# A change to a kernel

A Trainium2 kernel in Tile. Each change is traced through the code before it is run; then its result is given, and at the end why.

## The inputs

From the reference program:

~~~python
D_MODEL = 1024
BATCH = 1
SEQ = 1024
DEPTH = 2
N_MIXERS = 2
CONV_EXPAND = 2
CONV_WIDTH = D_MODEL * CONV_EXPAND
CONV_K = 3
HEAD_DIM = 64
HEADS_PER_GROUP = D_MODEL // HEAD_DIM
DILATED_GROUPS = ((128, 1), (512, 4), (2048, 16))
N_GROUPS = len(DILATED_GROUPS)
ATTN_WIDTH = HEADS_PER_GROUP * HEAD_DIM
QKV_COLS = N_GROUPS * 3 * ATTN_WIDTH
BLOCK = 128
N_BUCKETS = 32
MAX_DISTANCE = 2048
EPS = 1e-6
N_CONV_LAYERS = (DEPTH + 1) // 2
N_ATTN_LAYERS = DEPTH // 2
kernel_name = "hybrid_shortconv_dilated_attn_trunk"
_drawn_inputs = setup_inputs
def setup_inputs(seed: int = 0) -> dict:
    key = jax.random.key(seed)
    ks = jax.random.split(key, 12)
    f32 = jnp.float32
    nc, na = N_CONV_LAYERS, N_ATTN_LAYERS
    x = jax.random.normal(ks[0], (BATCH, SEQ, D_MODEL), f32)
    conv_norm = 1.0 + 0.1 * jax.random.normal(ks[1], (nc, D_MODEL), f32)
    conv_w_in = jax.random.normal(ks[2], (nc, D_MODEL, 4 * CONV_WIDTH), f32) * D_MODEL ** -0.5
    conv_w = jax.random.normal(ks[3], (nc, CONV_K, CONV_WIDTH), f32) * CONV_K ** -0.5
    conv_w_out = jax.random.normal(ks[4], (nc, CONV_WIDTH, D_MODEL), f32) * CONV_WIDTH ** -0.5
    attn_norm = 1.0 + 0.1 * jax.random.normal(ks[5], (na, D_MODEL), f32)
    attn_w_in = jax.random.normal(ks[6], (na, D_MODEL, QKV_COLS + ATTN_WIDTH), f32) * D_MODEL ** -0.5
    attn_q_gain = 1.0 + 0.1 * jax.random.normal(ks[7], (na, N_GROUPS, HEAD_DIM), f32)
    attn_k_gain = 1.0 + 0.1 * jax.random.normal(ks[8], (na, N_GROUPS, HEAD_DIM), f32)
    attn_w_out = jax.random.normal(ks[9], (na, ATTN_WIDTH, D_MODEL), f32) * ATTN_WIDTH ** -0.5
    rel_bias = 0.5 * jax.random.normal(ks[10], (N_BUCKETS, N_GROUPS * HEADS_PER_GROUP), f32)
    return {"x": x, "conv_norm": conv_norm, "conv_w_in": conv_w_in, "conv_w": conv_w,
            "conv_w_out": conv_w_out, "attn_norm": attn_norm, "attn_w_in": attn_w_in,
            "attn_q_gain": attn_q_gain, "attn_k_gain": attn_k_gain, "attn_w_out": attn_w_out,
            "rel_bias": rel_bias}
def setup_inputs(seed=0):
    import zlib
    import numpy as np
    out = dict(_drawn_inputs(seed))
    spreads = {}
    factors = {'attn_norm': 4.017, 'attn_q_gain': 8.0, 'attn_k_gain': 8.0}
    for name, (base, spread) in spreads.items():
        noise = np.random.default_rng([zlib.crc32(name.encode()), seed]).standard_normal(out[name].shape)
        drawn = base * np.exp(spread * noise) if base else spread * noise
        out[name] = __import__('jax').numpy.asarray(drawn.astype(out[name].dtype))
    for name, factor in factors.items():
        out[name] = (out[name] * factor).astype(out[name].dtype)
    return out
~~~

## The kernel

This version passes the check below. Parts that the changes do not touch are left out, as marked.

~~~python
import math
from contextlib import ExitStack
import numpy as np
import concourse.bass as bass
import concourse.tile as tile
from concourse import mybir
from concourse._compat import with_exitstack
F32 = mybir.dt.float32
F32R = mybir.dt.float32r
I32 = mybir.dt.int32
AF = mybir.ActivationFunctionType
OP = mybir.AluOpType
AX = mybir.AxisListType
PSUM = bass.MemoryType.PSUM
DRAM = bass.MemoryType.DRAM
P = 128
D = 1024
S = 1024
KT = D // P
HALF = 512
E = 2048
NE = E // P
H = 16
HP = H // 2
G = 3
EPS = 1e-6
NEG = -1.0e30
@with_exitstack
def trunk(ctx: ExitStack, tc: tile.TileContext, a, out):
    nc = tc.nc
    consts = ctx.enter_context(tc.tile_pool(name="consts", bufs=1))
    dram = ctx.enter_context(tc.tile_pool(name="dram", bufs=1, space=DRAM))
    pp = ctx.enter_context(tc.tile_pool(name="pp", bufs=3, space=PSUM))
    even = ctx.enter_context(tc.tile_pool(name="even", bufs=1, side="right"))
    nc.gpsimd.memset(even.tile([P, 8], F32, name="even"), 0.0)
    def const(name, shape):
        t = consts.tile(shape, F32, name=name)
        nc.gpsimd.dma_start(t, a[name])
        return t
    def load_w(src, n=1024, parts=1):
        w = {}
        list(load_parts(w, 0, src, parts, n))
        return w[0]
    def load_parts(w, k, src, parts, n=1024):
        lo = wp.tile([P, 1024], F32R, name="wlo", tag="wlo", bufs=3)[:, :n]
        hi = wp.tile([P, 1024], F32R, name="whi", tag="whi", bufs=3)[:, :n]
        raw = wp.tile([P, 1024], F32, name="wraw", tag="wraw", bufs=2)[:, :n]
        w[k] = hi, lo
        for c in range(parts):
            cs = slice(c * n // parts, (c + 1) * n // parts)
            nc.sync.dma_start(raw[:, cs], src[:, cs])
            nc.scalar.activation(hi[:, cs], raw[:, cs], AF.Copy)
            nc.vector.tensor_tensor(lo[:, cs], raw[:, cs], hi[:, cs].bitcast(F32), op=OP.subtract)
            yield
    def rsqrt(pool, src, n, name, y=None):
        if y is None:
            y = pool.tile([P, n], F32, name=name, tag=name)
        t = pool.tile([P, n], F32, name=name + "t", tag=name + "t")
        nc.vector.tensor_scalar(y.bitcast(I32), src.bitcast(I32), -0.5, 1597463007.0, op0=OP.mult, op1=OP.add)
        for _ in range(3):
            nc.vector.tensor_tensor(t, y, y, op=OP.mult)
            nc.vector.scalar_tensor_tensor(t, t, -0.5, src, op0=OP.mult, op1=OP.mult)
            nc.vector.scalar_tensor_tensor(y, t, 1.5, y, op0=OP.add, op1=OP.mult)
        return y
    g1 = consts.tile([P, KT], F32, name="conv_norm")
    nc.sync.dma_start(g1, a["conv_norm"])
    ident = const("ident", [P, P])
    ones = consts.tile([P, 1], F32, name="ones")
    nc.gpsimd.memset(ones, 1.0)
    ms2 = consts.tile([P, 8], F32, name="ms2")
    rtok = consts.tile([P, 8], F32, name="rtok")
    er2 = consts.tile([P, 32], F32, name="er2")
    sqacc = consts.tile([P, S], F32, name="sqacc")
    def mean_square(pool, acc, ps, n, view):
        for j in range(n):
            nc.tensor.matmul(ps[:, j:j + 1], view(acc, j), ones, start=True, stop=True)
    def stats(hf, pool, tmp):
        h4 = slice(4 * hf, 4 * hf + 4)
        ps = pool.tile([P, HALF], F32, name="pp", tag="pp")
        mean_square(tmp, sqacc, ps, 4, lambda t, j: t[:, hf * HALF + j * P:hf * HALF + (j + 1) * P])
        nc.vector.tensor_scalar(ms2[:, h4], ps[:, :4], 1.0 / D, EPS, op0=OP.mult, op1=OP.add)
        rsqrt(tmp, ms2[:, h4], 4, "rt", rtok[:, h4])
    def spread(hf, pool, tmp):
        cs = slice(hf * HALF, hf * HALF + HALF)
        for src in (rtok, ms2):
            pb = pool.tile([P, HALF], F32, name="pp", tag="pp")
# ... lines 87 to 89 left out
            if src is rtok:
                nc.scalar.activation(R1[:, cs], pb, AF.Copy)
            else:
                mt = tmp.tile([P, HALF], F32, name="tmp", tag="tmp", bufs=3 if hf else 1)
# ... lines 94 to 97 left out
    x1d = dram.tile([KT, P, S], F32, name="x1d")
    vecd = dram.tile([G, H, 512], F32, name="vecd")
    sk0 = dram.tile([H, P * 385], F32, name="sk0")
    sk1 = dram.tile([H, P * 385], F32, name="sk1")
    sk2 = dram.tile([H, P * 257], F32, name="sk2")
    yd = dram.tile([HP, P, S], F32, name="yd")
    nld = dram.tile([HP, S, 2, 4], F32, name="nld")
    fd = dram.tile([HP, G, 2, S], F32, name="fd")
    ydc = dram.tile([2, NE, P, HALF], F32, name="ydc")
    with tc.tile_pool(name="wq", bufs=1) as wq, tc.tile_pool(name="sl", bufs=1) as sl, \
            tc.tile_pool(name="rp", bufs=1, side="right") as rp, tc.tile_pool(name="cps", bufs=4, space=PSUM) as cps, \
            tc.tile_pool(name="cst", bufs=1, space=PSUM) as cst:
        R = rp.tile([P, S], F32, name="R")
        R2 = sqacc
        B = {}
        def block(tag):
            return sl.tile([P, 4, 2, HALF], F32R, name=tag, tag=tag)
        def ftile():
            t = cp.tile([P, HALF], F32, name="f", tag="f", bufs=15)
            return t
        def raw_w(src, parts=1):
            t = wq.tile([P, 1024], F32, name="wr", tag="wr", bufs=2)
            for c in range(parts):
                cs = slice(c * 1024 // parts, (c + 1) * 1024 // parts)
                nc.sync.dma_start(t[:, cs], src[:, cs])
            return t
        def split_w(src):
            t = wq.tile([P, 2, HALF], F32R, name="ws", tag="ws", bufs=8)
            nc.scalar.activation(t[:, 0], src, AF.Copy)
            nc.vector.tensor_tensor(t[:, 1], src, t[:, 0].bitcast(F32), op=OP.subtract)
            return t
        def load_x(hf):
            cs = slice(hf * HALF, hf * HALF + HALF)
            for kt in range(KT):
                xt = ftile()
                if kt % 4 == 0:
                    B[kt // 4, hf] = block(("b11", "b21", "b12", "b22")[2 * hf + kt // 4])
                if hf == kt == 0:
                    r0 = raw_w(a["conv_w_in"][0, 0], 2)
                    W[0] = [split_w(r0[:, :HALF])]
                nc.sync.dma_start(xt, a["x"][hf, kt])
                hi, lo = (B[kt // 4, hf][:, kt % 4, i] for i in range(2))
                nc.scalar.activation(hi, xt, AF.Copy, scale=g1[:, kt:kt + 1])
                nc.vector.scalar_tensor_tensor(lo, xt, g1[:, kt:kt + 1], hi.bitcast(F32), op0=OP.mult,
                                               op1=OP.subtract)
                if hf == kt == 0:
                    W[0].append(split_w(r0[:, HALF:]))
                if kt == 0:
                    nc.scalar.activation(sqacc[:, cs], xt, AF.Square)
                else:
                    nc.scalar.activation(xt, xt, AF.Square)
                    nc.gpsimd.tensor_tensor(sqacc[:, cs], sqacc[:, cs], xt, op=OP.add)
        def mixed(T):
            for i in range(4):
                v = {}
                for c in ((0, 0), (0, 1), (1, 1), (1, 0)):
                    v[c] = ftile()
                    nc.gpsimd.tensor_tensor(v[c], B[c][:, i, 0].bitcast(F32), B[c][:, i, 1].bitcast(F32), op=OP.add)
                a11, a12, a22, a21 = (v[c] for c in ((0, 0), (0, 1), (1, 1), (1, 0)))
                nc.vector.tensor_tensor(a11, a12, a11, op=OP.subtract)
                nc.vector.tensor_tensor(a12, a22, a12, op=OP.subtract)
                nc.vector.tensor_tensor(a22, a22, a11, op=OP.subtract)
                nc.vector.tensor_tensor(a21, a21, a22, op=OP.subtract)
                for n, t in ((2, a22), (1, a11), (3, a12), (4, a21)):
                    if i == 0:
                        T[n] = block(("t1", "t2", "t3", "b12")[n - 1])
                    nc.scalar.activation(T[n][:, i, 0], t, AF.Copy)
                    nc.vector.tensor_tensor(T[n][:, i, 1], t, T[n][:, i, 0].bitcast(F32), op=OP.subtract)
                yield
        rts = {}
        def row_stats(hf):
            cs = slice(hf * HALF, hf * HALF + HALF)
            ps = cst.tile([P, HALF], F32, name="st", tag="st")
            mean_square(cp, sqacc, ps, 4, lambda t, j: t[:, hf * HALF + j * P:hf * HALF + (j + 1) * P])
            ms = cp.tile([P, 4], F32, name="ms", tag="ms")
            nc.vector.tensor_scalar(ms, ps[:, :4], 1.0 / D, EPS, op0=OP.mult, op1=OP.add)
            rts[hf] = rsqrt(cp, ms, 4, "rt")
        def row_spread(hf):
            cs = slice(hf * HALF, hf * HALF + HALF)
            rt = rts[hf]
            pb = cst.tile([P, HALF], F32, name="st", tag="st")
            for j in range(4):
                nc.tensor.transpose(pb[:, j * P:(j + 1) * P], rt[:, j:j + 1].to_broadcast([P, P]), ident)
            nc.scalar.activation(R[:, cs], pb, AF.Copy)
            nc.scalar.activation(R2[:, cs], R[:, cs], AF.Square)
        cw = const("conv_w", [P, NE, 3])
        g2 = const("attn_norm", [P, KT])
        def tables(v):
            if v == 0:
                nc.gpsimd.dma_start(rel[:32], a["rel_bias"])
                nc.gpsimd.memset(rel[32:33], NEG)
            oh = ftile()[:33]
            nc.gpsimd.dma_start(oh, a["onehot"][v])
            def use():
                pv = cst.tile([P, HALF], F32, name="st", tag="st")
                nc.tensor.matmul(pv[:H], rel[:, v * H:(v + 1) * H], oh, start=True, stop=True)
                vs = ftile()[:H]
                nc.scalar.activation(vs, pv[:H], AF.Copy)
                nc.gpsimd.dma_start(vecd[v], vs)
            return use
        def skew(v, h0):
            sk, w = ((sk0, 384), (sk1, 384), (sk2, 256))[v]
            nc.gpsimd.dma_start(sk[h0:h0 + 4].rearrange("h (i m) -> i h m", m=w + 1)[:, :, :w],
                                vecd[v, h0:h0 + 4][None, :, :w].to_broadcast([P, 4, w]))
        with tc.tile_pool(name="cp", bufs=2, side="right") as cp, \
                tc.manual_schedule(engines={mybir.EngineType.PE}):
            rel = cp.tile([33, G * H], F32, name="rel", tag="rel", bufs=1)
            VB, US, TS, SZ = {}, {}, {}, {}
            def half(hf):
                return slice(hf * HALF, hf * HALF + HALF)
            def vb_of(e):
                if e not in VB:
                    VB[e] = cp.tile([P, 2 + S], F32, name="vb", tag="vb")
                    nc.gpsimd.memset(VB[e][:, 0:2], 0.0)
                return VB[e]
            def gate_z(e, hf, z):
                nc.scalar.activation(z, z, AF.Silu)
                nc.gpsimd.tensor_tensor(z, z, R[:, half(hf)], op=OP.mult)
                SZ[e, hf] = z
            def taps(e, hf):
                t = ftile()
                o, vb = hf * HALF, VB[e]
                nc.scalar.activation(t, vb[:, o:o + HALF], AF.Copy, scale=cw[:, e, 0:1])
                nc.vector.scalar_tensor_tensor(t, vb[:, o + 1:o + 1 + HALF], cw[:, e, 1:2], t, op0=OP.mult, op1=OP.add)
                nc.vector.scalar_tensor_tensor(t, vb[:, o + 2:o + 2 + HALF], cw[:, e, 2:3], t, op0=OP.mult, op1=OP.add)
                TS[e, hf] = t
            def close(e, hf, b):
                t = TS[e, hf]
                nc.vector.tensor_tensor(t, b, t, op=OP.mult)
                nc.gpsimd.tensor_tensor(t, t, SZ[e, hf], op=OP.mult)
                nc.gpsimd.dma_start(ydc[hf, e], t)
            W = {}
            def products(k, hf, pool=cps):
                ps = pool.tile([P, HALF], F32, name="pp", tag="pp")
                for kt in range(KT):
                    w, b = W[k][kt // 4], B[kt // 4, hf]
                    ws = slice(kt % 4 * P, kt % 4 * P + P)
                    nc.tensor.matmul(ps, w[:, 0, ws], b[:, kt % 4, 0], start=(kt == 0), stop=False)
                    nc.tensor.matmul(ps, w[:, 0, ws], b[:, kt % 4, 1], start=False, stop=False)
                    nc.tensor.matmul(ps, w[:, 1, ws], b[:, kt % 4, 0], start=False, stop=(kt == KT - 1))
                return ps
            def evac(e, k, hf, ps):
                cs = half(hf)
                if k == 0:
                    US[e, hf] = ftile()
                    nc.vector.tensor_tensor(US[e, hf], ps, R2[:, cs], op=OP.mult)
                elif k == 1:
                    nc.vector.tensor_tensor(vb_of(e)[:, 2 + hf * HALF:2 + hf * HALF + HALF], ps, US[e, hf], op=OP.mult)
                elif k == 2:
                    z = ftile()
                    nc.vector.tensor_tensor(z, ps, R[:, cs], op=OP.mult)
                    gate_z(e, hf, z)
                else:
                    taps(e, hf)
                    close(e, hf, ps)
            def plain_w(e, k, parts):
                r = raw_w(a["conv_w_in"][e, k], parts)
                W[k] = [split_w(r[:, :HALF]), split_w(r[:, HALF:])]
            with tc.manual_schedule(engines={mybir.EngineType.Activation}):
                ps = {}
                load_x(0)
                plain_w(0, 1, 2)
                plain_w(0, 2, 2)
                ps[0, 0] = products(0, 0)
                load_x(1)
                ps[1, 0] = products(1, 0)
                ps[2, 0] = products(2, 0)
                ps[0, 1] = products(0, 1)
                row_stats(0)
                ps[1, 1] = products(1, 1, pp)
                row_spread(0)
                ps[2, 1] = products(2, 1, pp)
                for k in range(3):
                    evac(0, k, 0, ps[k, 0])
                plain_w(0, 3, 2)
                row_stats(1)
                ps[3, 0] = products(3, 0)
                row_spread(1)
                for k in range(3):
                    evac(0, k, 1, ps[k, 1])
                evac(0, 3, 0, ps[3, 0])
                evac(0, 3, 1, products(3, 1))
            T = {}
            mix = mixed(T)
            for k in range(4):
                plain_w(1, k, 2)
                for hf in range(2):
                    evac(1, k, hf, products(k, hf))
                next(mix)
            def prepare(e, pr):
                w = {}
                r1, r2 = raw_w(a["conv_w_in"][e, 2 * pr], 2), raw_w(a["conv_w_in"][e, 2 * pr + 1], 2)
                lo_, up_ = slice(0, HALF), slice(HALF, 1024)
                def mix(x, y, op):
                    t = wq.tile([P, HALF], F32, name="sr", tag="sr", bufs=3)
                    nc.gpsimd.tensor_tensor(t, x, y, op=op)
                    return t
                w[1] = split_w(r1[:, lo_])
                yield w
                w[2] = split_w(r1[:, up_])
                yield w
                s1 = mix(r2[:, lo_], r2[:, up_], OP.add)
                s2 = mix(s1, r1[:, lo_], OP.subtract)
                w[6] = split_w(s2)
                yield w
                w[5] = split_w(s1)
                yield w
                s3 = mix(r1[:, lo_], r2[:, lo_], OP.subtract)
                w[7] = split_w(s3)
                yield w
                w[4] = split_w(r2[:, up_])
                yield w
                s4 = mix(r1[:, up_], s2, OP.subtract)
                w[3] = split_w(s4)
                yield w
            def product(ps, w, b, new, end):
                for k in range(4):
                    ws = slice(k * P, k * P + P)
                    nc.tensor.matmul(ps, w[:, 0, ws], b[:, k, 0], start=new and k == 0, stop=False,
                                     skip_group_check=not new)
                    nc.tensor.matmul(ps, w[:, 0, ws], b[:, k, 1], start=False, stop=False, skip_group_check=not new)
                    nc.tensor.matmul(ps, w[:, 1, ws], b[:, k, 0], start=False, stop=end and k == 3,
                                     skip_group_check=not new)
            def copied(ps):
                t = ftile()
                nc.scalar.activation(t, ps, AF.Copy)
                return t
            def added(ps, m):
                nc.vector.tensor_tensor(m, ps, m, op=OP.add)
                return m
            def pair(e, pr, w):
                v = {}
                X = lambda: v["x"]
                def p1():
                    v["x"] = pp.tile([P, HALF], F32, name="pp", tag="pp")
                    product(v["x"], w[1], B[0, 0], True, True)
                    v["m1"] = copied(v["x"])
                def p2():
                    z = cps.tile([P, HALF], F32, name="pp", tag="pp")
                    product(z, w[2], B[1, 0], True, True)
                    c11 = added(z, v["m1"])
                    if pr == 0:
                        nc.gpsimd.tensor_tensor(c11, c11, R2[:, half(0)], op=OP.mult)
                        US[e, 0] = c11
                    else:
                        nc.gpsimd.tensor_tensor(c11, c11, R[:, half(0)], op=OP.mult)
                        gate_z(e, 0, c11)
                def p6():
                    product(v["x"], w[6], T[2], False, True)
                    v["u2"] = copied(v["x"])
                def p5():
                    v["z"] = cps.tile([P, HALF], F32, name="pp", tag="pp")
                    product(v["z"], w[5], T[1], True, True)
                def p7():
                    product(v["x"], w[7], T[3], False, True)
                    v["c22"] = added(v["z"], copied(v["x"]))
                def p4():
                    product(v["x"], w[4], T[4], False, True)
                    if pr == 0:
                        nc.vector.tensor_tensor(vb_of(e)[:, 2:2 + HALF], v["x"], US[e, 0], op=OP.mult)
                        taps(e, 0)
                    else:
                        close(e, 0, v["x"])
                def p3():
                    product(v["z"], w[3], B[1, 1], False, True)
                    c12 = added(v["z"], v["u2"])
                    if pr == 0:
                        nc.gpsimd.tensor_tensor(c12, c12, R2[:, half(1)], op=OP.mult)
                        nc.vector.tensor_tensor(vb_of(e)[:, 2 + HALF:2 + S], v["c22"], c12, op=OP.mult)
                        taps(e, 1)
                    else:
                        nc.gpsimd.tensor_tensor(c12, c12, R[:, half(1)], op=OP.mult)
                        gate_z(e, 1, c12)
                        close(e, 1, v["c22"])
                return {1: p1, 2: p2, 3: p3, 4: p4, 5: p5, 6: p6, 7: p7}
            pairs = [(e, pr) for e in range(2, NE) for pr in range(2)]
            gens = [iter(prepare(*pairs[0]))]
            w = [list(gens[0])[-1]]
            last = None
            for n in range(len(pairs)):
                e, pr = pairs[n]
                if pr == 0:
                    if 3 <= e < 6:
                        use()
                    if 2 <= e < 5:
                        use = tables(e - 2)
                    if e >= 4:
                        skew((e - 4) // 4, 4 * ((e - 4) % 4))
                now = pair(e, pr, w[n])
                nxt = prepare(*pairs[n + 1]) if n + 1 < len(pairs) else iter(())
                for name, who in ((1, now), (2, now), (4, last), (6, now), (5, now), (3, last), (7, now)):
                    if who is not None:
                        who[name]()
                    got = next(nxt, None)
                    if got is not None and len(w) == n + 1:
                        w.append(got)
                last = now
            last[4]()
            last[3]()
    wp = ctx.enter_context(tc.tile_pool(name="wp", bufs=4, reuse_waits="tile"))
    bigp = ctx.enter_context(tc.tile_pool(name="bigp", bufs=1, side="right", reuse_waits="tile"))
    with tc.tile_pool(name="op", bufs=3, reuse_waits="tile") as op, \
            tc.tile_pool(name="x1p", bufs=10, reuse_waits="tile") as x1p, \
            tc.tile_pool(name="yq", bufs=1, reuse_waits="tile") as yq:
        x1t = {}
        h1 = None
        Y = {}
        def halves(hf, kt):
            return Y[hf, kt // 4][:, kt % 4, 0], Y[hf, kt // 4][:, kt % 4, 1]
        def split(hf):
            for kt in range(NE):
                if kt % 4 == 0:
                    Y[hf, kt // 4] = yq.tile([P, 4, 2, HALF], F32R, name="yq", tag=f"yq{kt // 4}")
                hi, lo = halves(hf, kt)
                y = op.tile([P, HALF], F32, name="yr", tag="yr", bufs=4)
                nc.sync.dma_start(y, ydc[hf, kt])
                nc.scalar.activation(hi, y, AF.Copy)
                nc.vector.tensor_tensor(lo, y, hi.bitcast(F32), op=OP.subtract)
        def make_h1(hf, dt):
            cs = slice(hf * HALF, hf * HALF + HALF)
            hi, lo = h1[:, dt, 0, cs], h1[:, dt, 1, cs]
            nc.scalar.activation(hi, x1t[hf, dt], AF.Copy, scale=g2[:, dt:dt + 1])
            nc.vector.scalar_tensor_tensor(lo, x1t[hf, dt], g2[:, dt:dt + 1], hi.bitcast(F32), op0=OP.mult,
                                           op1=OP.subtract)
        for hf in range(2):
            cs = slice(hf * HALF, hf * HALF + HALF)
            split(hf)
            if hf == 1:
                h1 = bigp.tile([P, KT, 2, S], F32R, name="h1", tag="big")
                for dt in range(KT):
                    make_h1(0, dt)
            for dt in range(KT):
                xt = op.tile([P, HALF], F32, name="xr", tag="xr")
                nc.gpsimd.dma_start(xt, a["x"][hf, dt])
                ps = pp.tile([P, HALF], F32, name="pp", tag="pp")
                for c in range(2):
                    whi, wlo = load_w(a["conv_w_out"][dt, c])
                    for k8 in range(8):
                        kt = c * 8 + k8
                        ws = slice(k8 * P, k8 * P + P)
                        hi, lo = halves(hf, kt)
                        nc.tensor.matmul(ps, whi[:, ws], hi, start=(kt == 0), stop=False)
                        nc.tensor.matmul(ps, whi[:, ws], lo, start=False, stop=False)
                        nc.tensor.matmul(ps, wlo[:, ws], hi, start=False, stop=(kt == NE - 1))
                x1 = x1p.tile([P, HALF], F32, name="x1", tag="x1")
                x1t[hf, dt] = x1
                nc.vector.tensor_tensor(x1, ps, xt, op=OP.add)
                nc.gpsimd.dma_start(x1d[dt, :, cs], x1)
                if dt == 0:
                    nc.scalar.activation(sqacc[:, cs], x1, AF.Square)
                else:
                    sq = op.tile([P, HALF], F32, name="sq", tag="sq", bufs=2)
                    nc.scalar.activation(sq, x1, AF.Square)
                    nc.gpsimd.tensor_tensor(sqacc[:, cs], sqacc[:, cs], sq, op=OP.add)
                if hf == 1:
                    make_h1(1, dt)
# ... lines 454 to 459 left out
    with tc.tile_pool(name="opp", bufs=1, space=PSUM) as opp, tc.tile_pool(name="ptp", bufs=2, space=PSUM) as ptp, \
            tc.tile_pool(name="sp", bufs=2, space=PSUM) as sp, \
            tc.tile_pool(name="ap", bufs=2) as ap, tc.tile_pool(name="sm", bufs=2) as sm, \
            tc.manual_schedule(engines={mybir.EngineType.PE}):
        def temp(shape):
            t = ap.tile(shape, F32, name="tmp", tag="tmp", bufs=3)
            return t
        def raw_tile():
            t = ap.tile([P, HALF], F32, name="raw", tag="raw", bufs=4)
            return t
        def qk_tile(dt):
            t = ap.tile([P, S], dt, name="qk", tag="qk", bufs=9)
            return t
        def blk(t, g, b):
            if g == 0:
                return t[:, b * P:(b + 1) * P]
            if g == 1:
                return t.rearrange("p (n s c) -> p c n s", n=2, c=4)[:, b // 2, b % 2]
            return t.rearrange("p (i r) -> p r i", r=8)[:, b]
# ... lines 479 to 481 left out
        def item(load=None):
            it = {"load": load, "thunks": [], "w": None}
            items.append(it)
            return it
        def project(it, load, hfs, done):
            it = item(load) if it is None else it
            def kt_step(hf, kt):
                cs = slice(hf * HALF, hf * HALF + HALF)
                whi, wlo = it["w"]
                if kt == 0:
                    it["ps"] = pp.tile([P, HALF], F32, name="pp", tag="pp")
                ps = it["ps"]
                ws = slice(kt * P, kt * P + P)
                nc.tensor.matmul(ps, whi[:, ws], h1[:, kt, 0, cs], start=(kt == 0), stop=False)
                nc.tensor.matmul(ps, whi[:, ws], h1[:, kt, 1, cs], start=False, stop=False)
                nc.tensor.matmul(ps, wlo[:, ws], h1[:, kt, 0, cs], start=False, stop=(kt == KT - 1))
                if kt == KT - 1:
                    done(hf, ps)
# ... lines 500 to 502 left out
        SZ = {}
        def proj_z(hp):
            def done(hf, ps):
                cs = slice(hf * HALF, hf * HALF + HALF)
                zs = temp([P, HALF])
                nc.vector.tensor_tensor(zs, ps, R1[:, cs], op=OP.mult)
                if hf == 0:
                    SZ[hp] = ap.tile([P, S], F32, name="sz", tag="sz", bufs=1)
                nc.scalar.activation(SZ[hp][:, cs], zs, AF.Silu)
            project(None, lambda: load_w(a["wz"][hp]), (0, 1), done)
        QK = {}
        def proj_qk(hp, g):
            u = {}
            def done(which):
                def f(hf, ps):
                    if "st" not in u:
                        u["st"] = sm.tile([P, 2, 32], F32, name="st", tag="st")
                    raw = raw_tile()
                    u[which, hf] = raw
                    nc.scalar.activation(raw, ps, AF.Copy, scale=gain[:, g, which:which + 1])
                    sq = temp([P, HALF])
                    nc.scalar.activation(sq, ps, AF.Square)
                    nc.vector.tensor_reduce(out=u["st"][:, which, hf * 16:(hf + 1) * 16],
                                            in_=sq.rearrange("p (c q) -> p c q", q=32), op=OP.add, axis=AX.X,
                                            apply_transpose=True)
                return f
            for which in range(2):
                project(None, lambda which=which: load_w(a["wqk"][hp, g, which]), (0, 1), done(which))
            def norm():
                pst = pp.tile([P, HALF], F32, name="pp", tag="pp")
                nc.tensor.matmul(pst[:, :64], swap, u["st"].rearrange("p w c -> p (w c)"), start=True, stop=True)
                ag = sm.tile([P, 2, 32], F32, name="ag", tag="ag")
                nc.vector.scalar_tensor_tensor(ag, pst[:, :64].rearrange("p (w c) -> p w c", w=2), 8.0 / 64,
                                               er2[:, None, :].to_broadcast([P, 2, 32]), op0=OP.mult, op1=OP.add)
                u["ri"] = rsqrt(sm, ag.rearrange("p w c -> p (w c)"), 64, "ri")
                QK[hp, g] = [qk_tile(F32) for _ in range(2)]
            def scale(which, hf):
# ... lines 540 to 547 left out
                o = t[which].rearrange("p (c s) -> p s c", c=c)[:, hf * n:(hf + 1) * n]
                eng = nc.vector if which == 0 else nc.gpsimd
                eng.tensor_tensor(o, raw.rearrange("p (s c) -> p s c", c=c), rb.rearrange("p (s c) -> p s c", c=c),
                                  op=OP.mult)
            return [norm] + [lambda w=w, hf=hf: scale(w, hf) for hf in range(2) for w in range(2)]
        VS = {}
        def proj_v(hp, g):
            vt = []
            def done(hf, ps):
                if hf == 0:
                    vt.append(ap.tile([P, S], F32, name="vt", tag="vt", bufs=1))
                cs = slice(hf * HALF, hf * HALF + HALF)
                nc.vector.tensor_tensor(vt[0][:, cs], ps, R1[:, cs], op=OP.mult)
            project(None, lambda: load_w(a["wv"][hp, g]), (0, 1), done)
            def turn(q):
                if q == 0:
                    VS[hp, g] = ap.tile([P, 8, P], F32, name="V", tag="V", bufs=2)
                pv = pp.tile([P, 4, P], F32, name="pp", tag="pp")
                for i in range(4):
                    nc.tensor.transpose(pv[:, i], blk(vt[0], g, 4 * q + i), ident)
                copy(VS[hp, g][:, 4 * q:4 * q + 4], pv)
            return [lambda q=q: turn(q) for q in range(2)]
        O = {}
        flip = [0]
        def copy(dst, src):
            flip[0] += 1
            if flip[0] % 2:
                nc.vector.tensor_copy(dst, src)
            else:
                nc.scalar.activation(dst, src, AF.Copy)
        def attention(hp, g):
            u = {}
            lo, up = slice(0, 64), slice(64, 128)
            def prefetch():
                bt = []
                n = 128 if g == 2 else 256
                sk, w = ((sk0, 384), (sk1, 384), (sk2, 256))[g]
                for s in range(2):
                    b0 = ap.tile([P, 256], F32, name="bt", tag="bt", bufs=4)
                    nc.gpsimd.dma_start(b0[:, :n], sk[2 * hp + s, 127:127 + P * w]
                                        .rearrange("(i m) -> i m", m=w)[:, :n])
                    bt.append(b0)
                u["bt"] = bt
            def begin():
                u["nl"] = sm.tile([P, 8, 4], F32, name="nl", tag="nl", bufs=3)
            def nml(j, s):
                return u["nl"][:, j, s:s + 1], u["nl"][:, j, 2 + s:3 + s]
            def make(js, first):
                c, xs, pts = [], [], []
                def A():
                    if first:
                        begin()
                    q, k = QK[hp, g]
                    ps = [sp.tile([P, 4, P], F32, name="ps", tag="ps") for _ in range(2)]
                    todo = []
                    for n, j in enumerate(js):
                        alone = g == 2 or (j == 0 if g == 0 else j % 2 == 0)
                        x0, nk = (n if g == 2 else 2 * n), 1 if alone else 2
                        vb = [j] if alone else [j - 1, j]
                        kv = slice(vb[0] * P, (j + 1) * P)
                        for s, hs in enumerate((lo, up)):
                            out_ = ps[s][:, x0:x0 + nk].rearrange("p a b -> p (a b)")
                            nc.tensor.matmul(out_, q[hs, j * P:(j + 1) * P], k[hs, kv], start=True, stop=True)
                        todo.append((x0, nk, j, slice(0 if nk == 2 or g == 2 else 128, 256 if nk == 2 or g < 2 else 128)))
                        c.extend((x0 + i, j, vb[i], i == 0, i == nk - 1) for i in range(nk))
                    for s in range(2):
                        xs.append(ap.tile([P, 4, P], F32, name="xs", tag="xs", bufs=4))
                        for x0, nk, j, bs in todo:
                            nm, L = nml(j, s)
                            x = xs[s][:, x0:x0 + nk].rearrange("p a b -> p (a b)")
                            nc.vector.tensor_tensor_reduce(out=x, in0=ps[s][:, x0:x0 + nk].rearrange("p a b -> p (a b)"),
                                                           in1=u["bt"][s][:, bs], op0=OP.add, op1=OP.min, scale=-1.0,
                                                           scalar=3e38, accum_out=nm)
                            nc.scalar.activation(x, x, AF.Exp, bias=nm, scale=-1.0, accum_out=L)
                def B():
                    if g == 2 and js[0] == 0:
                        u["ml"] = sm.tile([P, 8, 2, 4], F32, name="ml", tag="ml", bufs=1)
                        nc.gpsimd.dma_start(u["ml"], nld[hp].rearrange("(i r) g e -> i r g e", r=8))
                    n = len(c)
                    for s in range(2):
                        pt = ptp.tile([P, 4, P], F32, name="pt", tag="pt")
                        for i in range(n):
                            nc.tensor.transpose(pt[:, i], xs[s][:, c[i][0]], ident)
                        pts.append(ap.tile([P, 4, P], F32, name="pts", tag="pts"))
                        copy(pts[s][:, :n], pt[:, :n])
                def C():
                    if js[0] % 4 == 0:
                        u["po"] = opp.tile([P, 4, P], F32, name="po", tag="po")
                    po = u["po"]
                    V = VS[hp, g]
                    for i, (x, j, vb, f, l) in enumerate(c):
                        for s, hs in enumerate((lo, up)):
                            nc.tensor.matmul(po[hs, j % 4], V[:, vb, hs], pts[s][:, i], start=f, stop=l)
                    if js[-1] % 4 == 3:
                        finish(js[-1] // 4)
                return [A, B, C]
            def finish(q):
                if q == 0:
                    O[hp, g] = ap.tile([P, S], F32, name="o", tag="o", bufs=3)
# ... lines 647 to 658 left out
                elif g == 1:
                    for n in range(2):
                        nc.gpsimd.dma_start(nld[hp, :, 1].rearrange("(n s c) e -> n s c e", n=2, c=4)[n],
                                            u["nl"].rearrange("p (c n) e -> p n c e", n=2)[:, n])
                else:
                    weights()
            def weights():
                ml = u["ml"]
                nm, L = u["nl"][:, :, 0:2], u["nl"][:, :, 2:4]
                f = sm.tile([P, 8, 3, 2], F32, name="f", tag="f", bufs=1)
                den = sm.tile([P, 8, 3, 2], F32, name="den", tag="den", bufs=1)
                mx = sm.tile([P, 8, 1, 2], F32, name="mx", tag="mx", bufs=1)
                fo = sm.tile([P, 3, 2, 8], F32, name="fo", tag="fo", bufs=1)
                nc.vector.tensor_tensor(mx[:, :, 0], ml[:, :, 0, 0:2], ml[:, :, 1, 0:2], op=OP.min)
                nc.vector.tensor_tensor(mx[:, :, 0], mx[:, :, 0], nm, op=OP.min)
                nc.vector.tensor_tensor(f[:, :, 0:2], mx.to_broadcast([P, 8, 2, 2]), ml[:, :, :, 0:2], op=OP.subtract)
                nc.vector.tensor_tensor(f[:, :, 2], mx[:, :, 0], nm, op=OP.subtract)
                nc.scalar.activation(f, f, AF.Exp)
                nc.vector.tensor_tensor(den[:, :, 0:2], f[:, :, 0:2], ml[:, :, :, 2:4], op=OP.mult)
                nc.vector.tensor_tensor(den[:, :, 2], f[:, :, 2], L, op=OP.mult)
                nc.vector.tensor_tensor(den[:, :, 0], den[:, :, 0], den[:, :, 1], op=OP.add)
                nc.vector.tensor_tensor(mx[:, :, 0], den[:, :, 0], den[:, :, 2], op=OP.add)
                nc.vector.reciprocal(mx, mx)
                nc.vector.tensor_tensor(fo.rearrange("p w s r -> p r w s"), f, mx.to_broadcast([P, 8, 3, 2]), op=OP.mult)
                nc.gpsimd.dma_start(fd[hp].rearrange("w s (i r) -> i w s r", r=8), fo)
                for w in range(G):
                    fb = ap.tile([P, S], F32, name="fb", tag="fb", bufs=2)
# ... lines 686 to 688 left out
            def D():
                o = [O[hp, w] for w in range(G)]
                for hf in range(2):
                    cs = slice(hf * HALF, hf * HALF + HALF)
                    for w in range(G):
                        eng = nc.gpsimd if w == 0 else nc.vector
                        eng.tensor_tensor(o[w][:, cs], o[w][:, cs], u["fb", w][:, cs], op=OP.mult)
                    nc.vector.tensor_tensor(o[1][:, cs], o[1][:, cs], o[2][:, cs], op=OP.add)
                    nc.vector.tensor_tensor(o[1][:, cs], o[1][:, cs], o[0][:, cs], op=OP.add)
                    nc.vector.tensor_tensor(SZ[hp][:, cs], o[1][:, cs], SZ[hp][:, cs], op=OP.mult)
                if hp < 6:
                    nc.gpsimd.dma_start(yd[hp], SZ[hp])
                else:
                    split_y(hp, SZ[hp])
            steps = []
            for q in range(2):
                for js in ([[4 * q, 4 * q + 1, 4 * q + 2, 4 * q + 3]] if g == 2 else
                           [[4 * q, 4 * q + 1], [4 * q + 2, 4 * q + 3]]):
                    steps.append(make(js, not steps))
# ... lines 708 to 715 left out
        for n, (hp, g) in enumerate(units):
# ... lines 717 to 721 left out
            for i, f in enumerate(norm):
                th.insert((5, 7, 10, 13, 16)[i] + i, (0.15 if i == 0 else 0.0, f))
            if n == 0:
                items[1]["thunks"].insert(4, (1.0, lambda: stats(1, pp, sm)))
                items[2]["thunks"].insert(4, (1.0, lambda: spread(1, pp, ap)))
            marks[hp, g] = turns[-1][0]
        def load_y(kt):
            t = qk_tile(F32)
            nc.sync.dma_start(t, yd[kt])
            return t
        def split_y(kt, src, hfs=(0, 1)):
# ... lines 733 to 736 left out
            else:
                if "t" not in y2:
                    y2["t"] = bigp.tile([P, KT, 2, S], F32R, name="y2", tag="big")
                y2[kt] = [y2["t"][:, kt, 0], y2["t"][:, kt, 1]]
            hi, lo = y2[kt]
            for hf in hfs:
                cs = slice(hf * HALF, hf * HALF + HALF)
                nc.scalar.activation(hi[:, cs], src[:, cs], AF.Copy)
                nc.vector.tensor_tensor(lo[:, cs], src[:, cs], hi[:, cs].bitcast(F32), op=OP.subtract)
        def early():
            y2["raw"] = [load_y(0), load_y(1)]
            split_y(0, y2["raw"][0])
            split_y(1, y2["raw"][1])
            y2["raw"] += [load_y(2), load_y(3)]
        def late(hf):
            if hf == 0:
                y2["raw"] += [load_y(4), load_y(5)]
            for kt in range(2, 6):
                split_y(kt, y2["raw"][kt], (hf,))
        part = {}
        def out1(dt):
            it = item(lambda: load_w(a["wo1"][dt], 768))
            def step(hf, kt):
                cs = slice(hf * HALF, hf * HALF + HALF)
                if hf == 0 and kt == 0:
                    if dt < 6:
                        part[dt] = qk_tile(F32)
                    else:
                        part[dt] = ap.tile([P, S], F32, name="V", tag="V", bufs=2)
                    nc.gpsimd.dma_start(part[dt], x1d[dt])
                whi, wlo = it["w"]
                if kt == 0:
                    it["ps", hf] = pp.tile([P, HALF], F32, name="pp", tag="pp")
# ... lines 770 to 785 left out
        for at, (t0, t1) in turns[:-1]:
            items[at]["thunks"].insert(4, (0.5, t0))
            items[at]["thunks"].insert(10, (0.5, t1))
        t0, t1 = ((0.5, fn) for fn in turns[-1][1])
        first = items[tail]["thunks"]
        first[:] = ([(0.0, lambda: late(0))] + first[0:2] + first[6:8] + [t0] + first[2:4] + [t1] +
                    first[4:6] + [(0.0, lambda: late(1)), wait] + first[8:])
        flat = []
        ends = {}
# ... lines 795 to 804 left out
        def fill(to):
            while pos[0] < len(flat) and pos[1] < to:
                c, f = flat[pos[0]]
                f()
                pos[0] += 1
                pos[1] += c
        LEAD = 14.0
        LAST = 15.0
        steps = []
        begins = {}
        AHEAD = 1
# ... lines 816 to 834 left out
        for dt in range(KT):
            ws = slice(dt * P, dt * P + P)
            for hf in range(2):
                cs = slice(hf * HALF, hf * HALF + HALF)
                ps = pp.tile([P, HALF], F32, name="pp", tag="pp")
# ... lines 840 to 846 left out
def t5_bucket(dist):
    d = np.maximum(dist, 1).astype(np.float32)
    large = 16 + (np.log(d / np.float32(16)) / np.float32(math.log(2048 / 16)) * np.float32(16)).astype(np.int32)
    return np.where(dist < 16, dist, np.minimum(large, 31))
def onehots():
    oh = np.zeros((G, 33, 512), np.float32)
    m = np.arange(512)
    n = 127 - m
    for v, (step, dil, ok) in enumerate([
            (255 - m, 1, m < 383),
            (255 - m, 4, m < 383),
            (n // 2, 16, (m < 255) & (n % 2 == 0))]):
        ok = ok & (step >= 0) & (step <= 128)
        row = np.where(ok, t5_bucket(np.clip(step, 0, 128) * dil), 32)
        oh[v, row, m] = 1.0
    return oh
def blocks(w, kt, n):
    k, c = w.shape
    return np.ascontiguousarray(w.reshape(k // (kt * P), kt, P, c // n, n).transpose(3, 0, 2, 1, 4)
                                .reshape(c // n, k // (kt * P), P, kt * n))
def kernel(x, conv_norm, conv_w_in, conv_w, conv_w_out, attn_norm, attn_w_in, attn_q_gain, attn_k_gain, attn_w_out,
# ... lines 868 to 879 left out
    arrays = {
# ... lines 881 to 891 left out
        "gain": f(np.tile(np.stack([np.asarray(attn_q_gain)[0], np.asarray(attn_k_gain)[0]], 1), (1, 1, 2))
# ... lines 893 to 899 left out
    args = {n: nc.dram_tensor(f"in_{n}", v.shape, mybir.dt.from_np(v.dtype), kind="ExternalInput").ap()
            for n, v in arrays.items()}
    o = nc.dram_tensor("out_x", (KT, P, S), F32, kind="ExternalOutput").ap()
# ... lines 903 to 907 left out
~~~

## The check

Each version is built for the chip and then run in the instruction-level simulator with its race detector on. The run must end, and the outputs must be finite and agree with the reference within bounds. A version can fail by a data race, a semaphore race, a deadlock, NaN or inf, wrong values, a read of memory that it has not written, or a refusal by the build. The simulator fills memory that was never written with NaN and refuses most reads of bytes that still belong to an earlier tile. Tile gives a tile its slot at its first write; tiles of one tag take their slots in the order in which the code first writes them, while other ready work may be reordered; a deadlock over slots is found when the kernel is built. The race detector takes semaphore waits and drains, with what follows from them, as order. Queue order serves between TensorE's matmuls and transposes, except in the row-tile case below; on another engine it does not order a compute instruction's write after an earlier compute instruction's read, whatever the distance. It also counts as data races, when nothing orders them, two engines on one PSUM bank and 32-partition quadrant, reads included; two matmuls from different row tiles of one tiling mode into one bank and quadrant; and two Pool instructions in which different Q7 cores both read or both write the same 16 partitions, the cores being counted from each operand's start partition. A wait on an engine's compute instruction covers its earlier compute instructions. Most reads of SBUF or PSUM bytes last written under another tensor's name are refused, padding included.

## Change 1, to the kernel above

~~~diff
--- before.py
+++ after.py
@@ -109,7 +109,7 @@
             tc.tile_pool(name="cst", bufs=1, space=PSUM) as cst:
         R = rp.tile([P, S], F32, name="R")
         R2 = sqacc
-        B = {}
+        B, X = {}, {}
         def block(tag):
             return sl.tile([P, 4, 2, HALF], F32R, name=tag, tag=tag)
         def ftile():
@@ -129,7 +129,7 @@
         def load_x(hf):
             cs = slice(hf * HALF, hf * HALF + HALF)
             for kt in range(KT):
-                xt = ftile()
+                xt = X[hf, kt] = ftile()
                 if kt % 4 == 0:
                     B[kt // 4, hf] = block(("b11", "b21", "b12", "b22")[2 * hf + kt // 4])
                 if hf == kt == 0:
@@ -142,6 +142,10 @@
                                                op1=OP.subtract)
                 if hf == kt == 0:
                     W[0].append(split_w(r0[:, HALF:]))
+        def squares(hf, k0, k1):
+            cs = slice(hf * HALF, hf * HALF + HALF)
+            for kt in range(k0, k1):
+                xt = X[hf, kt]
                 if kt == 0:
                     nc.scalar.activation(sqacc[:, cs], xt, AF.Square)
                 else:
@@ -254,16 +258,20 @@
                 r = raw_w(a["conv_w_in"][e, k], parts)
                 W[k] = [split_w(r[:, :HALF]), split_w(r[:, HALF:])]
             with tc.manual_schedule(engines={mybir.EngineType.Activation}):
-                ps = {}
+                ps, T = {}, {}
+                mix = mixed(T)
                 load_x(0)
                 plain_w(0, 1, 2)
+                squares(0, 0, 4)
                 plain_w(0, 2, 2)
                 ps[0, 0] = products(0, 0)
+                squares(0, 4, 8)
                 load_x(1)
                 ps[1, 0] = products(1, 0)
                 ps[2, 0] = products(2, 0)
                 ps[0, 1] = products(0, 1)
                 row_stats(0)
+                squares(1, 0, 8)
                 ps[1, 1] = products(1, 1, pp)
                 row_spread(0)
                 ps[2, 1] = products(2, 1, pp)
@@ -271,19 +279,19 @@
                     evac(0, k, 0, ps[k, 0])
                 plain_w(0, 3, 2)
                 row_stats(1)
+                next(mix)
                 ps[3, 0] = products(3, 0)
                 row_spread(1)
                 for k in range(3):
                     evac(0, k, 1, ps[k, 1])
                 evac(0, 3, 0, ps[3, 0])
                 evac(0, 3, 1, products(3, 1))
-            T = {}
-            mix = mixed(T)
             for k in range(4):
                 plain_w(1, k, 2)
+                if k < 3:
+                    next(mix)
                 for hf in range(2):
                     evac(1, k, hf, products(k, hf))
-                next(mix)
             def prepare(e, pr):
                 w = {}
                 r1, r2 = raw_w(a["conv_w_in"][e, 2 * pr], 2), raw_w(a["conv_w_in"][e, 2 * pr + 1], 2)
@@ -396,11 +404,13 @@
             last[3]()
     wp = ctx.enter_context(tc.tile_pool(name="wp", bufs=4, reuse_waits="tile"))
     bigp = ctx.enter_context(tc.tile_pool(name="bigp", bufs=1, side="right", reuse_waits="tile"))
+    nc.gpsimd.memset(bigp.tile([P, 80], F32, name="even2", tag="even2"), 0.0)
     with tc.tile_pool(name="op", bufs=3, reuse_waits="tile") as op, \
             tc.tile_pool(name="x1p", bufs=10, reuse_waits="tile") as x1p, \
             tc.tile_pool(name="yq", bufs=1, reuse_waits="tile") as yq:
         x1t = {}
         h1 = None
+        nc.gpsimd.memset(op.tile([P, 104], F32, name="even", tag="even", bufs=1), 0.0)
         Y = {}
         def halves(hf, kt):
             return Y[hf, kt // 4][:, kt % 4, 0], Y[hf, kt // 4][:, kt % 4, 1]
@@ -421,6 +431,7 @@
                                            op1=OP.subtract)
         for hf in range(2):
             cs = slice(hf * HALF, hf * HALF + HALF)
+            first = [load_w(a["conv_w_out"][0, c]) for c in range(2)]
             split(hf)
             if hf == 1:
                 h1 = bigp.tile([P, KT, 2, S], F32R, name="h1", tag="big")
@@ -431,7 +442,7 @@
                 nc.gpsimd.dma_start(xt, a["x"][hf, dt])
                 ps = pp.tile([P, HALF], F32, name="pp", tag="pp")
                 for c in range(2):
-                    whi, wlo = load_w(a["conv_w_out"][dt, c])
+                    whi, wlo = load_w(a["conv_w_out"][dt, c]) if dt else first[c]
                     for k8 in range(8):
                         kt = c * 8 + k8
                         ws = slice(k8 * P, k8 * P + P)
~~~

### Trace

1. The diff, hunk by hunk.
 - `B, X = {}, {}` and `xt = X[hf, kt] = ftile()`: the x tiles (tag "f", 15 slots of [128, 512]) are kept by name.
 - `squares(hf, k0, k1)`: the squaring half of `load_x` becomes its own function, writing `sqacc` and `xt`.
 - Schedule block: `T` and `mix` are made earlier; `squares` is called as (0,0,4), (0,4,8), (1,0,8); the first `next(mix)` moves inside the Activation `manual_schedule`, after `row_stats(1)`.
 - Loop over `k`: `next(mix)` runs before the products, for k < 3.
 - `even2` [128, 80] in `bigp` and `even` [128, 104] in `op`: memsets only.
 - `first = [load_w(...)]` before `split(hf)`: tags wlo, whi (3 slots) and wraw (2 slots).

2. Names. `load_x` and `squares` use the outer dict `X`. Inside `pair`, `X = lambda: v["x"]` is local to that function and hides nothing needed there. `T` is filled by the generator and read in `p4` to `p7`. Trips of `mix`: one in the block plus k = 0, 1, 2 gives four, and `for i in range(4)` yields four times. Every T slice is therefore written before `pair` reads it.

3. Do the held x tiles exhaust tag "f"? `load_x(0)` takes slots 1 to 8. Both `squares(0, ...)` calls precede `load_x(1)` in Activation order. `load_x(1)` takes seven fresh slots, and its eighth tile takes one freed by the hf = 0 squares: the GpSimd add into `sqacc` is the last reader, and it depends on nothing later. There is no cycle here.

4. Is `sqacc` complete before it is reduced? `row_stats(0)` comes after `squares(0, 4, 8)`, and `row_stats(1)` after `squares(1, 0, 8)`. `R2 = sqacc` is overwritten on half 0 by `row_spread(0)`, after the half-0 matmuls of `row_stats(0)`; `squares(1, ...)` touches only half 1. The tracked dependencies cover this.

5. Now the moved `next(mix)`. Block tags come from `("b11", "b21", "b12", "b22")[2 * hf + kt // 4]`. For kt = 0..3 and hf = 1 the index is 2, so `B[0, 1]` lives in "b12". In `mixed`, trip i = 0 runs `T[n] = block(("t1", "t2", "t3", "b12")[n - 1])`, so `T[4]` also takes tag "b12". Pool `sl` has `bufs=1`: there is one slot for both tiles.

6. Who still reads `B[0, 1]` after trip 0 is issued?
 - `products(3, 1)` of e = 0, through `B[kt // 4, hf]` with kt < 4.
 - `products(k, 1)` of e = 1 for k = 0, 1, 2, 3.
 - `mixed` trips i = 1, 2, 3, in the GpSimd add for c = (0, 1).
 The slot is released only after all accessors of the old tile. So the first write of `T[4]`, `nc.scalar.activation(T[n][:, i, 0], t, AF.Copy)` with n = 4 and i = 0, must wait for every one of these.

7. Does that already block the version before the change? There `next(mix)` ran after the `with` on Activation had closed. The T[4] copy could be deferred while later ready Activation work (the splits of `plain_w(1, k)`, Silu, taps) went first. The four a21 tiles stay parked in "f" meanwhile, which 15 slots allow. That explains how the old form escapes.

8. In the new form the copy stands inside `tc.manual_schedule(engines={mybir.EngineType.Activation})`, so Activation keeps the written order. Trip 0 issues t2, t1, t3 copies, whose slots are free, and then the T[4] copy. Behind it in the same block stand:
 - `nc.scalar.activation(R[:, cs], pb, AF.Copy)` and the Square into R2 of `row_spread(1)`;
 - the Silu of `evac(0, 2, 1)`;
 - the Copy in `taps(0, 0)` and in `taps(0, 1)`.
 None of them can start until "b12" is released.

9. Can all readers of step 6 finish without those Activation instructions? `plain_w(0, 3, 2)` is before trip 0, so `W[3]` exists and `products(3, 0)` and `products(3, 1)` can run. For e = 1, `split_w` needs Activation copies written after the block. If they stay behind the stuck copy, `products(0, 0)` of e = 1 never gets its weights, and the cycle is closed.

10. Suppose instead that those later copies could pass the stuck one, being outside the block. PSUM pool `cps` has four slots. The products taken there are (0,0), (1,0), (2,0), (0,1), (3,0), (3,1) of e = 0. The evacuations of hf = 0, k = 0..2 free three slots, using R and R2 half 0 from `row_spread(0)`. Three tiles stay held: (0,1) needs R2 half 1, which comes from `row_spread(1)`; (3,0) and (3,1) are released by `close`, which reads `TS`, which needs the blocked `taps` copies. One slot is left. e = 1 (0, hf 0) passes through it; then (0, hf 1) takes it and its evacuation `ps, R2[:, cs]` needs R2 half 1, which is stuck. Product (1, hf 0) has no slot, so `products(3, 1)` of e = 1 never reads `B[0, 1]`. The cycle stands under either reading of the scheduler.

11. Could the old tile's slot be handed over early, making this a stale read instead? The release waits on all accessors, so the new tile does not get the slot early. The outcome is waiting, not overwriting.

12. Remaining places. `first` holds two of three wlo/whi slots; dt = 0 loads nothing more, and dt = 1 takes the third, then those freed by dt = 0's matmuls. Wraw cycles over two slots, freed by Activation and Vector, without needing `split`. Both memsets write SBUF tiles that nobody reads, 320 and 416 bytes per partition. Those changes close.

13. Weighing: the one fault is a slot cycle. The ordered T[4] copy waits for the release of `B[0, 1]`, whose remaining readers need Activation work placed behind that copy. It is certain on every schedule that keeps the manual order, and nothing earlier fails. The lines left out (within `spread`, `attention` and so on) do not bear on it. The forecast is a deadlock over slots, found when the kernel is built.

Verdict before the run: it deadlocks (chance of passing: 5 in 100).

### Result

The version deadlocked.

~~~text
DeadlockException: Deadlock detected!
Tile vb_1084 (needed by I-1085, InstMemset from kernel.py::215) is waiting for a slot of tag 'vb' (without tag= or offset=, a tile's tag is its name) of pool 'cp' (bufs=2); all of that tag's slots are held by vb_418, vb_693.
Tile b12_474 (needed by I-475, InstActivation from kernel.py::168) is waiting for a slot of tag 'b12' (without tag= or offset=, a tile's tag is its name) of pool 'sl' (bufs=1); all of that tag's slots are held by b12_217.
Tile ws_888 (needed by I-889, InstActivation from kernel.py::126) is waiting for a slot of tag 'ws' (without tag= or offset=, a tile's tag is its name) of pool 'wq' (bufs=8); all of that tag's slots are held by ws_559, ws_562, ws_642, ws_645, ws_725, ws_728, ws_812, ws_815.
Tile wr_936 (needed by I-937, InstDMACopy from kernel.py::122) is waiting for a slot of tag 'wr' (without tag= or offset=, a tile's tag is its name) of pool 'wq' (bufs=2); all of that tag's slots are held by wr_882, wr_885.
Tile pp_612 (needed by I-613, InstMatmult from kernel.py::239) is waiting for a slot of tag 'pp' (without tag= or offset=, a tile's tag is its name) of pool 'cps' (bufs=4); all of that tag's slots are held by pp_300, pp_477, pp_523, pp_585.
Tile sr_912 (needed by I-913, InstTensorTensor from kernel.py::301) is waiting for a slot of tag 'sr' (without tag= or offset=, a tile's tag is its name) of pool 'wq' (bufs=3); all of that tag's slots are held by sr_894, sr_896, sr_904.
If the tiles on a line above must be live at the same time, raise bufs= for their tag or give some of them another tag.
  line 914, in kernel: with tile.TileContext(nc, schedule_with_timeline_sim=True) as tc:
~~~

## Trying a fix

Steps 5 to 8 found it: `b12_474` is `T[4]`, `b12_217` is `B[0, 1]`, and I-475 is the ordered Activation copy. The full `pp` and `ws` slots and the other waits follow. Trip 0 has to be issued after the Activation block closes, as there its copy can be deferred.

~~~diff
--- before.py
+++ after.py
@@ -280,5 +280,4 @@
                 plain_w(0, 3, 2)
                 row_stats(1)
-                next(mix)
                 ps[3, 0] = products(3, 0)
                 row_spread(1)
@@ -287,4 +286,5 @@
                 evac(0, 3, 0, ps[3, 0])
                 evac(0, 3, 1, products(3, 1))
+            next(mix)
             for k in range(4):
                 plain_w(1, k, 2)
~~~

The row_spread(1), Silu and taps copies no longer stand behind the T[4] copy, so the e = 1 products and trips 1 to 3 can release b12. Four trips still run before pair. Tag f then holds at most about eleven tiles at trip 3: parked a21 tiles, one trip, two SZ and two taps, below 15. The hoisted weight loads and even memsets could still hide a second fault, chiefly of space, but their counts close. Chance of passing: 85 in 100.

The patched version passed the check.

The run confirms that ordering trip 0's `T[4]` copy inside the Activation block was the fault; the patched version was not run on a chip. It cures the deadlock, and the three trips in the loop stay ahead of their products. It gives up trip 0's place inside the Activation block, though trip 0 is still written ahead of the e = 1 products, earlier than before the change. "Trip 0 has to be issued after" is too strong: its t1 to t3 copies need no slot of "b12", only the `T[4]` copy does.

## Why change 1 failed

The deciding rules are that a tag with one slot is handed over only after every accessor of the old tile, and that a manually scheduled engine keeps its written order. The first comes from `bufs=1` in `sl`, the second from `tc.manual_schedule`; the message confirms the slot and its holder, and does not name the order.

Before the change the same copy stood after that block, so later Activation work could go ahead of it and let the remaining readers finish.

On a chip. The build stops while the instructions are being ordered, so no program exists and nothing reaches a chip.

The trace in hindsight. Steps 5 to 8 decided it, by the right cause. False steps:
- Step 3, "the GpSimd add into `sqacc` is the last reader": the kt = 0 tile has no such add; a Square writes `sqacc` directly.
- Step 10, "e = 1 (0, hf 0) passes through it": counting ids, pp_585 is likely that product (24 matmuls, one US tile and its multiply lead to pp_612), and it is still held. So pp_612 is likely (0, hf 1), and the wait comes before "Product (1, hf 0)". The `US` tile of pp_585 likely queues in tag "f" behind the blocked `taps` tiles; the message has no "f" line.

Step 9's open doubt is settled: eight ws tiles of e = 1 were likely allocated, so later splits did pass I-475. No step rested on left-out lines.

To carry over. When work that reuses a tag whose slots are all held (here the one slot of "b12") moves into a manually ordered engine block, list the old tile's remaining readers and check whether any needs instructions written behind the new tile's first write on that engine.
